# A change to a kernel

A Trainium2 kernel in raw Bass. Each change is traced through the code before it is run; then its result is given, and at the end why.

## The inputs

From the reference program:

~~~python
D_MODEL = 1024
BATCH = 1
SEQ = 256
DEPTH = 2
SSD_HEADS = 16
SSD_HEAD_DIM = 64
D_SSD = SSD_HEADS * SSD_HEAD_DIM
SSD_GROUPS = 2
SSD_STATE = 128
SSD_CONV = 4
SSD_CHUNK = 256
CONV_DIM = D_SSD + 2 * SSD_GROUPS * SSD_STATE
ATT_HEADS = 8
ATT_HEAD_DIM = 128
D_ATT = ATT_HEADS * ATT_HEAD_DIM
IDX_HEADS = 8
IDX_HEAD_DIM = 64
TOPK_MAX = 256
Q_BLOCK = 128
ROPE_THETA = 500000.0
ATT_ROPE_DIM = ATT_HEAD_DIM // 4
IDX_ROPE_DIM = IDX_HEAD_DIM // 4
D_MIX = D_SSD + D_ATT
D_FF = 2816
EPS = 1e-6
MIX_SPLITS = (D_SSD, CONV_DIM, SSD_HEADS, D_ATT, D_ATT, D_ATT,
              IDX_HEADS * IDX_HEAD_DIM, IDX_HEAD_DIM, IDX_HEADS)
SPLIT_POINTS = tuple(int(p) for p in np.cumsum(MIX_SPLITS)[:-1])
D_IN_PROJ = sum(MIX_SPLITS)
GRID_W = 64
CTX_LEN = 256
HEAD_DIM = 64
CONV_W = 512
CONV_K = 31
NA_HEADS = 8
NA_W = NA_HEADS * HEAD_DIM
NA_KH_MAX = 8
NA_KW = 16
NA_QCW = 16
NA_KCW = 32
NA_NCB = GRID_W // NA_QCW
GQA_Q_HEADS = 8
GQA_KV_HEADS = 2
N_BRANCH = 3
NEG = -1e30
def setup_inputs(seed=0):
    out = dict(first_inputs(seed))
    for name, value in second_inputs(seed + 1).items():
        if name != "x":
            out[name + "_2"] = value
    return out
def setup_inputs(seed=0):
    import zlib
    import numpy as np
    out = dict(_drawn_inputs(seed))
    spreads = {}
    factors = {'ssd_norm': 2.9,
     'norm_ffn2': 4.273,
     'final_norm': 2.768,
     'b_mod_2': 4.257,
     'norm1_g_2': 6.229,
     'norm2_g_2': 2.67,
     'conv_b_2': 8.0,
     'conv_ln_g_2': 6.093,
     'conv_ln_b_2': 8.0,
     'na_rpb_2': 8.0,
     'q_norm_g_2': 8.0,
     'k_norm_g_2': 8.0}
    for name, (base, spread) in spreads.items():
        noise = np.random.default_rng([zlib.crc32(name.encode()), seed]).standard_normal(out[name].shape)
        drawn = base * np.exp(spread * noise) if base else spread * noise
        out[name] = jnp.asarray(drawn.astype(out[name].dtype))
    for name, factor in factors.items():
        out[name] = (out[name] * factor).astype(out[name].dtype)
    return out
~~~

## The kernel

This version passes the check below. Parts that the changes do not touch are left out, as marked.

~~~python
from contextlib import ExitStack
import concourse.bass as bass
from concourse import mybir
F32 = mybir.dt.float32
F32R = mybir.dt.float32r
I32 = mybir.dt.int32
ALU = mybir.AluOpType
ACT = mybir.ActivationFunctionType
AX = mybir.AxisListType
P = 128
D = 1024
T = 256
KD = D // P
DEPTH = 2
FF = 2816
# ... lines 16 to 19 left out
SSD_H, SSD_P = 16, 64
# ... lines 21 to 23 left out
ATT_H = 8
TOPK = 64
COL_Z, COL_XBC, COL_DT, COL_QKV, COL_QI, COL_KI = 0, 1024, 2560, 2576, 5648, 6160
N_KW = 72
# ... lines 28 to 35 left out
GRID = 64
# ... lines 37 to 39 left out
NW = 6
SLOT = 2048
PC = 256
# ... lines 43 to 45 left out
NUP = 3
MIX_ORDER = [("xbc", 6), ("dt", 1), ("kw", 1), ("qidx", 2), ("z", 4), ("qkv", 12)]
# ... lines 48 to 56 stand in the diff
TP1 = 6.28125
TP2 = 0.0019350051879882812
TP3 = TWO_PI - TP1 - TP2
ROUND = 12582912.0
class At:
    def __init__(self, const=0, terms=()):
        self.const, self.terms = const, tuple(terms)
# ... lines 64 to 67 left out
    def times(self, m):
        return At(self.const * m, [(r, c * m) for r, c in self.terms])
    def over(self, m):
        assert all(c % m == 0 for _, c in self.terms)
        return At(self.const // m, [(r, c // m) for r, c in self.terms])
    @property
    def val(self):
        v = self.const
# ... lines 76 to 81 stand in the diff
        nonlocal item
        nonlocal thirds
        for i in range(FF_IN_PIECES):
            out.append((name + "_in", i, item + i))
        item += FF_IN_PIECES
        for i in range(FF_OUT_PIECES):
            out.append((name + "_out", i, item + i // 3 if i % 3 == 2 else ("third", thirds + i // 3 * 2 + i % 3)))
# ... lines 89 to 101 stand in the diff
    ff("ffn2")
    return out, item
LAYER1, ITEMS1 = layer_pieces()
PIECES1 = len(LAYER1)
# ... lines 106 to 121 stand in the diff
DVE_START, DVE_CHAIN1, POOL_CHAIN1 = 18, 93, 20
def halves_of(layer):
# ... lines 124 to 127 left out
def layer2_pieces(item, layer):
    out = []
    for name, n in PROJ2:
        for i in range(n):
            out.append((name, i, item + (i | 1 if name == "glu" else i)))
        item += n
    for br in BRANCH2:
        for i in range(4):
            out.append(("gate_" + br, i, item))
            item += 1
        for i in range(2):
            out.append(("branch_" + br, i, item + 1))
# ... lines 140 to 152 left out
PARAMS = {}
def param_rows():
    at = 0
# ... lines 156 to 164 left out
def program(nc, g, out):
    with ExitStack() as ctx:
        address = {}
        def sb(name, cols, dt=F32):
            address[name] = -(-nc.sbuf_base // 32) * 32
            return ctx.enter_context(nc.sbuf_tensor(name, [P, cols], dt))
        def sem(name):
            return ctx.enter_context(nc.semaphore(name))
        ring = sb("ring", NW * SLOT)
        xT = sb("xT", 2 * KD * T)[:, :].rearrange("p (h c t) -> p h c t", h=2, c=KD)
        hT_flat = sb("hT", 2 * KD * T)
        hT = hT_flat[:, :].rearrange("p (h c t) -> p h c t", h=2, c=KD)
        sq_flat = sb("sq", 2 * KD * T)
        sq = sq_flat[:, :].rearrange("p (h c t) -> p h c t", h=2, c=KD)
        R = sb("R", 12288)
        Q = sb("Q", 6144)
        G = sb("G", 3584)
        A2 = sb("A2", 2048)
        gkT = sb("gkT", 512)
        bias_na = sb("bias_na", 2 * T)[:, :].rearrange("p (b j) -> p b j", b=2)
        params = sb("params", PARAM_TILES * P)
        modraw = sb("modraw", DEPTH * 96)
        ident = sb("ident", P)
        ones = sb("ones", P)
        tri = sb("tri", 2 * T)[:, :].rearrange("p (s l) -> p s l", s=2)
        caus = sb("caus", 2 * T)[:, :].rearrange("p (s l) -> p s l", s=2)
        namask = sb("namask", T)
        gain_qk = sb("gain_qk", DEPTH * 2 * HD)[:, :].rearrange("p (l k d) -> p l k d", l=DEPTH, k=2)
# ... lines 193 to 199 stand in the diff
            return G[:, 0:KD * T].rearrange("p (h c t) -> p h c t", h=1, c=KD)
        slots = [ring[:, i * SLOT:(i + 1) * SLOT] for i in range(NW)]
# ... lines 202 to 208 left out
        hid_up, hid_low = [over(name, "R", i * KF * T, KF * T).rearrange("p (c t) -> p c t", c=KF)
                           for i, name in enumerate(("hid_up", "hid_low"))]
# ... lines 211 to 217 stand in the diff
        IW = 648
        idxt = R[:, 9264:9264 + 2 * IW].rearrange("p (s n) -> p s n", s=2)
        qiT = R[:, 10560:10560 + 1024].rearrange("p (c t) -> p c t", c=4)
        kiT = R[:, 11584:11584 + T]
        qkv = Q[:, :].rearrange("p (s n) -> p s n", s=2)
        qT = sq_flat[:, 0:2048].rearrange("p (h t) -> p h t", h=ATT_H)
        kT = sq_flat[:, 2048:4096].rearrange("p (h t) -> p h t", h=ATT_H)
# ... lines 225 to 232 left out
        def sm(i, kind):
            third = G[:, 2048:2560] if kind == "b1" else sq_flat[:, 0:512]
# ... lines 235 to 242 left out
        cin = R[:, 4096:4096 + KC2 * cin_pitch].rearrange("p (c t) -> p c t", c=KC2)
        cout = R[:, 8192:10240].rearrange("p (c t) -> p c t", c=KC2)
        naoT = R[:, 8192:10240].rearrange("p (c t) -> p c t", c=KC2)
        goT = R[:, 10240:12288].rearrange("p (c t) -> p c t", c=KC2)
        lnsq = R[:, 10240:12288].rearrange("p (c t) -> p c t", c=KC2)
# ... lines 248 to 257 left out
        angle = Q[:, 3072:3072 + 256].rearrange("p (i s f) -> p i s f", i=8, s=2)
        rp_raw = Q[:, 4096:4096 + 2 * RPB_C].rearrange("p (s c) -> p s c", s=2)
# ... lines 260 to 266 stand in the diff
        top8 = take(16).rearrange("p (s k) -> p s k", s=2)
        wi = take(16).rearrange("p (s k) -> p s k", s=2)
        dcol = take(16)
        mx, nmx, rsum, rinv = [take(6).rearrange("p (b s) -> p b s", b=3) for _ in range(4)]
# ... lines 271 to 277 stand in the diff
        cos2 = trig2[:, 0:64].rearrange("p (s r f) -> p s r f", s=2, r=2)
        sin2 = trig2[:, 64:128].rearrange("p (s r f) -> p s r f", s=2, r=2)
        freq_row = angle[:, 7, 0, :]
        root = pT[1]
        psum = [ctx.enter_context(nc.psum_tensor(f"bank{i}", [P, 512], F32)) for i in range(8)]
        pair = [(psum[0], psum[1]), (psum[2], psum[3])]
        M = psum[4:8]
        rpb_scratch = nc.dram_tensor("rpb_scratch", (DEPTH * 8 * RPB_R, PADC), F32, kind="Internal").ap()
        def pcol(name, i=0, layer=None, per=0):
            at = PARAMS[name][0] + i
            if layer is None:
                return params[:, at:at + 1]
            v = layer.times(per) + at
            return params[:, bass.ds(v.val, 1)] if v.terms else params[:, v.const:v.const + 1]
        landed = [sem(f"weights_landed{i}") for i in range(NW)]
        gemm_filled = sem("gemm_filled")
        pair_free = [sem("pair_free0"), sem("pair_free1")]
        ident_landed, consts_landed = sem("ident_landed"), sem("consts_landed")
# ... lines 296 to 302 stand in the diff
        sq_ready, ssq_filled, root_ready = sem("sq_ready"), sem("ssq_filled"), sem("root_ready")
# ... lines 304 to 361 left out
        mod = modraw[:, :].rearrange("p (l c v) -> p l c v", l=DEPTH, v=2)
# ... lines 363 to 395 left out
        def woven_before(layer, i, kind):
            what, b, n, part, parts = woven(layer).get(i - 1, (None, 0, 0, 0, 0))
            return (b, n) if what == kind and part == parts - 1 else None
        def filled(eng, item):
            eng.wait_ge(gemm_filled, (item + (FILLED_START + 1)).val)
        def evicted(eng, item):
            eng.wait_ge(pair_free[item.const % 2], (item.over(2) + 2).val)
        def all_evicted(eng, end):
            evicted(eng, end + (-1))
            evicted(eng, end + (-2))
        def piece_of(pos):
            return slots[pos.const % NW], landed[pos.const % NW]
        def apart(eng):
            eng.sem_inc(waits_apart, 1)
# ... lines 410 to 426 left out
        def _(sp):
            def load(pos, src, k, cols, before):
                slot, landed_here = piece_of(pos)
# ... lines 430 to 434 left out
                sp.dma_start(slot[:, 0:k * cols].rearrange("p (k n) -> p k n", k=k), src).then_inc(landed_here, 16)
            def rows(w, l):
                at = w[bass.ds(l.val, 1)] if l.terms else w[l.const:l.const + 1]
                return at.rearrange("a (k p) n -> p (a k) n", p=P)
            def layer1_source(name, i, l):
                if name in ("ffn1_in", "ffn2_in"):
                    w = rows(g["w_" + name], l)
                    at = (i // 2) * PC + (i % 2) * FF
# ... lines 443 to 454 left out
                at, n = {"xbc": (COL_XBC, PC), "dt": (COL_DT, SSD_H), "kw": (COL_KI, N_KW), "qidx": (COL_QI, PC),
# ... lines 456 to 489 left out
            for layer in range(DEPTH):
# ... lines 491 to 493 left out
                for name, i, end in pieces:
                    ends[pos] = ("third", At(end[1])) if isinstance(end, tuple) else At(end)
                    before = ends[pos - NW]
                    if name == "ffn_in":
                        at = (i // 2) * PC + (i % 2) * FF
# ... lines 499 to 515 left out
                    else:
                        at = {"glu": C2_A + (CONV2 if i % 2 == 0 else 0) + (i // 2) * PC - i * PC,
# ... lines 518 to 528 left out
        def _(pool):
# ... lines 530 to 541 left out
            def rotate(x1, x2, cos, sin, tmp, chain, ready):
# ... lines 543 to 546 left out
                chain(pool.tensor_tensor(x1, tmp[0], tmp[1], ALU.subtract))
                return pool.tensor_tensor(x2, tmp[2], tmp[3], ALU.add).then_inc(ready, 1)
# ... lines 549 to 555 stand in the diff
                all_evicted(pool, mix + 10)
                for s in range(2):
# ... lines 558 to 560 left out
                    rotate(v[:, :, 0:8], v[:, :, 8:16], cs_, sn_, tmp, chain, roped_idx)
                    pool.wait_ge(roped_idx, (l.times(4) + (2 * s + 1)).val)
# ... lines 563 to 569 stand in the diff
                    v = qkv[:, s, 0:2048].rearrange("p (h d) -> p h d", h=16)
                    cs_, sn_ = [t[:, s, :].unsqueeze(1).broadcast_to([P, 16, 16]) for t in (cos1, sin1)]
                    rotate(v[:, :, 0:16], v[:, :, 16:32], cs_, sn_, [rope1[:, n] for n in range(4)], chain, roped_qk)
                assert chain.n == POOL_CHAIN1, chain.n
            filled(pool, At((DEPTH - 1) * ITEMS1 + FF2_ITEM))
            pool.dma_start(ctx_stage, g["ctx_2"].rearrange("a (s p) n -> p (a s) n", p=P)).then_inc(ctx_landed, 16)
            chain = Chain(pool, pool_done, At(DEPTH * POOL_CHAIN1))
            item, unit, bias_n, used = ITEM2, UNITS1, 0, 0
            for layer in range(DEPTH):
# ... lines 579 to 581 left out
                all_evicted(pool, At(item))
# ... lines 583 to 606 left out
                def load_bias(n):
                    h, qt = n // 2, n % 2
                    if n >= 2:
                        pool.wait_ge(s_masked, unit + n - 1)
                    for rr in range(2):
                        first = (layer * 8 + h) * RPB_R + RPB_R // 2 - (2 * qt + rr)
                        src = bass.AP(rpb_scratch.tensor, first * PADC, [[1, GRID], [PADC, 4], [1, GRID]])
                        dst = bias_na[rr * GRID:(rr + 1) * GRID, n % 2, :].rearrange("p (a b) -> p a b", a=4)
                        pool.dma_start(dst, src).then_inc(bias_landed[n % 2], 16)
# ... lines 616 to 635 left out
        def _(act):
            act.dma_start(ident[:, :], g["c_ident"]).then_inc(ident_landed, 16)
# ... lines 638 to 640 left out
            for dst, name in ((ones[:, :], "c_ones"), (tri, "c_tri"), (caus, "c_caus"),
                              (namask[:, :], "c_namask"), (trig2[:, :], "c_trig2")):
                act.dma_start(dst, g[name]).then_inc(consts_landed, 16)
# ... lines 644 to 646 left out
            for dst, name in ((dt_bias_r, "dt_bias"), (exp_a, "a_log"), (dskip_r, "d_skip")):
                act.dma_start(dst, g[name].rearrange("l h -> (l h)").partition_broadcast(P))\
                   .then_inc(consts_landed, 16)
            act.dma_start(pos_int, g["positions"].rearrange("a (c p) -> (a c) p", p=P)).then_inc(consts_landed, 16)
# ... lines 651 to 656 stand in the diff
            act.wait_ge(angles_ready, 2)
            act.activation(sin1, angle[:, 2], ACT.Sin).then_inc(trig_ready, 1)
            act.activation(cos1, angle[:, 4], ACT.Sin).then_inc(trig_ready, 1)
            def item_done(first):
                return lambda i: evicted(act, first + i)
# ... lines 662 to 671 left out
            def split_up(f, p):
                slot, landed_here = piece_of(f.pos + p)
                act.wait_ge(landed_here, ((f.pos + p).over(NW).times(16) + 16).val)
                n = f.width(p)
                act.activation(uppers[p.const % NUP][:, 0:n], slot[:, 0:n], ACT.Copy).then_inc(up_ready, 1)
# ... lines 677 to 713 left out
            def take_item(it, dsts, func=ACT.Copy):
                for n, (dst, src) in enumerate(dsts):
                    ins = act.activation(dst, src, func)
                    if n == len(dsts) - 1:
                        ins.then_inc(pair_free[it.const % 2], 1)
            def banks(it):
                return pair[it.const % 2]
            def token_halves(bank):
                return bank[:, :].rearrange("p (s n) -> p s n", s=2)
# ... lines 723 to 736 left out
            def out_unit(u0, i, dst, rows_, n):
                act.wait_ge(o_filled, (u0 + (i + 1)).val)
                act.activation(dst, M[3][rows_, 0:n], ACT.Copy).then_inc(o_ready, 1)
            with act.Fori(0, DEPTH) as lr:
                l = layer_base(lr)
                items, poss = l.times(ITEMS1), l.times(PIECES1)
# ... lines 743 to 750 left out
                mix = items + MIX_ITEM
                squares(norm + 1, 1, item_done(mix + (-4)))
                for i in range(6):
                    it = mix + i
                    filled(act, it)
                    take_item(it, [(xraw[:, 2 * i + b, 3:3 + T], banks(it)[b][:, 0:T]) for b in range(2)])
                it = mix + 7
                filled(act, it)
                kw = banks(it)[0][:, 0:2 * N_KW].rearrange("p (s n) -> p s n", s=2)
                take_item(it, [(idxt[:, :, 512:576], kw[:, :, 0:64]), (idxt[:, :, 640:648], kw[:, :, 64:72])])
# ... lines 761 to 764 left out
                for i in range(2):
                    it = mix + (8 + i)
                    filled(act, it)
                    take_item(it, [(idxt[:, :, PC * i:PC * (i + 1)], token_halves(banks(it)[0]))])
                act.wait_ge(rp_stored, 16)
                for i in range(4):
                    it = mix + (10 + i)
                    filled(act, it)
                    take_item(it, [(zT[:, 2 * i + b, :], banks(it)[b][:, 0:T]) for b in range(2)], ACT.Silu)
# ... lines 774 to 791 stand in the diff
                    act.activation(dst, src.rearrange("p (c t) -> p c t", c=2) if w == 512 else src, ACT.Copy)\
                       .then_inc(idxT_ready, 1)
                for u in range(8):
                    act.wait_ge(logit_filled, (l.times(8) + (u + 1)).val)
                    if u >= 2:
                        act.wait_ge(score_step, (l.times(16) + 2 * (u - 1)).val)
                    for e in range(2):
# ... lines 799 to 806 stand in the diff
                    act.activation(xtok[:, s, 512 * q:512 * (q + 1)], M[(n + 1) % 4][:, :], ACT.Copy)\
                       .then_inc(xtok_ready, 1)
                for h in range(SSD_H + 2):
# ... lines 810 to 819 stand in the diff
                       .then_inc(ysq_ready, 1)
# ... lines 821 to 824 left out
                for j in range(8):
                    act.wait_ge(qkT_filled, (l.times(8) + (j + 1)).val)
                    dst = (qT if j < 4 else kT)[:, 2 * (j % 4):2 * (j % 4) + 2, :]
                    act.activation(dst, M[(j + 3) % 4][:, :].rearrange("p (h t) -> p h t", h=2), ACT.Copy)\
                       .then_inc(qkT_ready, 1)
                u0 = l.times(ATT_H)
# ... lines 831 to 838 stand in the diff
                        out_unit(u0, i - 3, yaT[:, i - 3, :], slice(0, P), T)
                f = SplitFFN(l.times(2) + 1, items + FF2_ITEM, poss + FF2_PIECE)
                squares(norm + 2, 1, item_done(items + (FF2_ITEM - 4)), f)
                ffn(f)
            squares(At(3 * DEPTH), 1, item_done(At(ITEM2 - 4)))
            item, pos, unit = ITEM2, PIECE2, UNITS1
            n_norm = 3 * DEPTH + 1
            def shift(scaled, layer, base, nh):
                for c in range(KD):
                    for hf in range(nh):
                        act.wait_ge(h_scaled, scaled * KD + c + 1)
                        ins = act.activation(hT[:, hf, c, :], hT[:, hf, c, :], ACT.Identity,
                                             bias=mod[:, layer, base + c, hf:hf + 1])
                    ins.then_inc(h_ready, 1)
            for layer in range(DEPTH):
# ... lines 854 to 942 left out
                for i in range(len(units) + 4):
# ... lines 944 to 947 left out
                    if 3 <= i < len(units) + 3:
                        kind, h, qt = units[i - 3]
                        dst = naoT if kind.startswith("na") else goT
# ... lines 951 to 967 left out
        def _(pe):
            pe.sem_inc(gemm_filled, FILLED_START)
# ... lines 970 to 972 left out
            def start_item(it):
                pe.wait_ge(pair_free[it.const % 2], (it.over(2) + 1).val)
                return pair[it.const % 2]
            def arrived(pos):
                slot, landed_here = piece_of(pos)
                pe.wait_ge(landed_here, (pos.over(NW).times(16) + 16).val)
                return slot
# ... lines 980 to 993 left out
            def glu_pieces(item, pos, nh, n_pairs):
                def one(it, ps):
                    w = [arrived(ps), arrived(ps + 1)]
                    for j in range(2):
                        bank = start_item(it + j)
# ... lines 999 to 1002 left out
                        mm.then_inc(gemm_filled, 1)
# ... lines 1004 to 1009 left out
            def ffn(f, h_before):
                def one(p):
                    it = f.item + p
                    bank = start_item(it)
# ... lines 1014 to 1022 left out
                    mm.then_inc(gemm_filled, 1)
# ... lines 1024 to 1030 left out
                for p in range(FF_IN_PIECES, FF_PIECES):
                    n, third = divmod(p - FF_IN_PIECES, 3)
                    it = f.item + (FF_IN_PIECES + n)
                    bank = start_item(it) if third == 0 else pair[it.const % 2]
# ... lines 1035 to 1044 left out
                    mm.then_inc(gemm_filled if third == 2 else third_used, 1)
            def form_b(it, w, rhs, cols, n_k, nT, first=0, part=0, parts=1):
                bank = start_item(it) if part == 0 else pair[it.const % 2]
# ... lines 1048 to 1052 left out
                if part == parts - 1:
                    mm.then_inc(gemm_filled, 1)
            def form_a(it, w, cols, n_tiles):
                bank = start_item(it)
                for s in range(n_tiles):
                    o = bank[s // 2][:, cols * (s % 2):cols * (s % 2 + 1)]
                    for k in range(KD):
                        mm = pe.matmul(o, hT[:, s // 2, k, 128 * (s % 2):128 * (s % 2 + 1)],
                                       w[:, k * cols:(k + 1) * cols], start=k == 0, stop=k == KD - 1)
                mm.then_inc(gemm_filled, 1)
            def attention(u0, units, s_mm, o_mm, after=None):
                n = len(units)
                for i in range(n + 3):
                    if i < n:
                        kind, h, qt = units[i]
                        if i >= 2:
                            pe.wait_ge(s_masked, (u0 + (i - 1)).val)
                        s_mm(M[i % 2], kind, h, qt).then_inc(s_filled, 1)
                    if after:
                        after(i)
                    if 2 <= i < n + 2:
                        j = i - 2
                        kind, two = units[j][0], units[j][0] not in ("na", "g")
# ... lines 1076 to 1082 left out
                    if i >= 3:
                        j = i - 3
                        kind, h, qt = units[j]
# ... lines 1086 to 1088 left out
                        o_mm(M[3], pT[j % 2], kind, h, qt).then_inc(o_filled, 1)
            pe.wait_ge(x_landed, 16)
            pe.wait_ge(ident_landed, 16)
            turned(stage)
            pe.wait_ge(params_landed, 16 * len(param_dmas()))
            for n in range(PARAM_TILES):
# ... lines 1095 to 1097 left out
                mm = pe.transpose(M[n // 4][:, 128 * (n % 4):128 * (n % 4) + rows_], prow[0:rows_, n, :],
                                  ident[0:rows_, 0:rows_])
                if n in (3, 4):
                    mm.then_inc(small_filled, 1)
            pe.wait_ge(x_ready, 6)
# ... lines 1103 to 1108 stand in the diff
                sum_squares(norm, 1)
                ffn(SplitFFN(l.times(2), items, poss), norm.times(KD))
                sum_squares(norm + 1, 1)
                pe.wait_ge(h_ready, ((norm + 1).times(KD) + KD).val)
                mix = items + MIX_ITEM
                n = 0
                for name, count in MIX_ORDER[:-1]:
                    for i in range(count):
                        w = arrived(poss + (MIX_PIECE + n))
                        if name in ("xbc", "z"):
                            form_b(mix + n, w, lambda k: hT[:, 0, k, :], PC, KD, T)
# ... lines 1120 to 1146 stand in the diff
                        c, s = 2 * n + q // 2, q % 2
                        mm = pe.transpose(M[n][:, 128 * q:128 * (q + 1)], idxt[:, s, 128 * c:128 * (c + 1)],
                                          ident[:, :])
                    mm.then_inc(idxT_filled, 1)
                for u in range(8):
# ... lines 1152 to 1156 left out
                    for e in range(2):
                        r = slice(HD * e, HD * (e + 1))
# ... lines 1159 to 1166 stand in the diff
                pe.matmul(M[0][:, 16:32], tri[:, 0, 128:256], adt[:, 0, :], start=True, stop=False)
                pe.matmul(M[0][:, 16:32], tri[:, 1, 128:256], adt[:, 1, :], start=False, stop=True)\
                  .then_inc(cs_filled, 1)
                pe.wait_ge(xconv_ready, (l.times(KC1) + KD).val)
                for n in range(4):
# ... lines 1172 to 1174 left out
                    for c in range(4):
                        mm = pe.transpose(M[(n + 1) % 4][:, 128 * c:128 * (c + 1)],
                                          xconv[:, 4 * q + c, 128 * s:128 * (s + 1)], ident[:, :])
# ... lines 1178 to 1185 left out
                for i in range(SSD_H + 1):
                    if i < SSD_H:
# ... lines 1188 to 1190 left out
                        if i >= 2:
                            pe.wait_ge(seg_ready, (l.times(SSD_H) + (i - 1)).val)
                        bank = M[i % 2]
                        pe.matmul(bank[:, 0:T], adt[:, 0, i:i + 1].to_broadcast([P, P]), tri[:, 0, :],
# ... lines 1195 to 1204 stand in the diff
                        if h >= 2:
                            pe.wait_ge(y_evicted, (l.times(SSD_H) + (h - 1)).val)
                        bank, c = M[2 + h % 2], h // 2
                        pe.matmul(bank[:, 0:T], xtok[:, 0, 128 * c:128 * (c + 1)], mt[h % 2][:, 0:T],
                                  start=True, stop=False)
                        pe.matmul(bank[:, 128:T], xtok[:, 1, 128 * c:128 * (c + 1)], mt[h % 2][:, T:384],
# ... lines 1211 to 1218 left out
                for j in range(8):
                    if j >= 4:
                        pe.wait_ge(qkT_ready, (l.times(8) + (j - 3)).val)
                    for q in range(4):
                        c, s = 2 * j + q // 2, q % 2
                        mm = pe.transpose(M[(j + 3) % 4][:, 128 * q:128 * (q + 1)], qkv[:, s, 128 * c:128 * (c + 1)],
                                          ident[:, :])
                    mm.then_inc(qkT_filled, 1)
                pe.wait_ge(qkT_ready, (l.times(8) + 8).val)
                def s_mm(bank, kind, h, qt):
                    for s in range(2):
                        mm = pe.matmul(bank[:, T * s:T * (s + 1)], qT[:, h, 128 * s:128 * (s + 1)], kT[:, h, :],
                                       start=True, stop=True)
                    return mm
                def o_mm(bank, probs, kind, h, qt):
                    for s in range(2):
                        mm = pe.matmul(bank[:, 0:T], qkv[:, s, 2 * D + 128 * h:2 * D + 128 * (h + 1)],
# ... lines 1236 to 1243 stand in the diff
                        mixer_output(MIXO_AT_UNITS.index(i), ysT)
                attention(l.times(ATT_H), [("b1", h, 0) for h in range(ATT_H)], s_mm, o_mm, between)
                pe.wait_ge(o_ready, (l.times(ATT_H) + ATT_H).val)
# ... lines 1247 to 1249 left out
                ffn(SplitFFN(l.times(2) + 1, items + FF2_ITEM, poss + FF2_PIECE), (norm + 2).times(KD))
# ... lines 1251 to 1254 left out
            item, pos, unit = ITEM2, PIECE2, UNITS1
            n_norm, n_h = 3 * DEPTH + 1, 3 * DEPTH
            for layer in range(DEPTH):
# ... lines 1258 to 1332 left out
                def between(i):
                    if i not in woven(layer):
                        return
                    what, b, n, part, parts = woven(layer)[i]
                    if what == "gate":
                        gates(b, n, part, parts)
                    else:
                        pe.wait_ge(o_ready, unit + len(units) // 2)
# ... lines 1341 to 1343 left out
                pe.wait_ge(o_ready, unit)
# ... lines 1345 to 1347 left out
                for i in range(4):
                    form_b(At(br + 24 + i), arrived(At(brp + 18 + i)), lambda k: y2[:, k, 0:nT], PC, KD, nT)
# ... lines 1350 to 1358 left out
            for n in range(4):
                s, q = n // 2, n % 2
                for c in range(4):
                    mm = pe.transpose(M[n][:, 128 * c:128 * (c + 1)], hT[:, 0, 4 * q + c, 128 * s:128 * (s + 1)],
                                      ident[:, :])
                mm.then_inc(outT_filled, 1)
        @block.vector
# ... lines 1366 to 1371 stand in the diff
                   .then_inc(x_ready, 2)
# ... lines 1373 to 1384 left out
            for k, quarter in ((1, 0.0), (3, 0.25)):
                start(dve.tensor_scalar(angle[:, k], angle[:, 0], 1 / TWO_PI, quarter, ALU.mult, ALU.add))
            start.settle()
            for k in (1, 3):
                start(dve.tensor_scalar(angle[:, k], angle[:, k], ROUND, None, ALU.add))
# ... lines 1390 to 1408 left out
            dve.wait_ge(cc_ready, 1)
# ... lines 1410 to 1420 left out
            def split_low(f, p):
                slot, _ = piece_of(f.pos + p)
# ... lines 1423 to 1426 left out
            def ffn(f, norm_n, gain, chain, residual_gain, half=0, shift=None):
# ... lines 1428 to 1464 left out
                with dve.Fori(0, full) as r:
                    for j in range(NW):
                        def chunk(v, b, n):
                            at = v[:, bass.ds(r * NW + (j - 1 + b), n), :]
# ... lines 1469 to 1497 left out
            def mask_unit(u0, i, kind, chain, bias_n=None):
                b, buf = i % 3, sm(i, kind)
                bank = M[i % 2]
# ... lines 1501 to 1514 left out
                else:
                    dve.tensor_scalar(buf, bank[:, :], HD_SCALE, None, ALU.mult).then_inc(s_masked, 1)
# ... lines 1517 to 1534 left out
            with dve.Fori(0, DEPTH) as lr:
                l = layer_base(lr)
                items, poss, norm = l.times(ITEMS1), l.times(PIECES1), l.times(3)
# ... lines 1538 to 1541 left out
                mix = items + MIX_ITEM
# ... lines 1543 to 1566 left out
                dve.tensor_tensor(dtr, pair[it.const % 2][0][:, 0:32].rearrange("p (s h) -> p s h", s=2),
                                  head_rows(dt_bias_r), ALU.add).then_inc(pair_free[it.const % 2], 1)
# ... lines 1569 to 1580 left out
                for u in range(8):
                    s = u // 4
                    dve.wait_ge(relu_ready, (l.times(8) + (u + 1)).val)
                    for e in range(2):
# ... lines 1585 to 1587 left out
                        dve.scalar_tensor_tensor(out=score[:, s, :], in0=relu_buf[:, u % 2, T * e:T * (e + 1)],
                                                 scalar=wi[:, s, h:h + 1],
                                                 in1=score[:, s, :] if h else caus[:, s, :], op0=ALU.mult,
                                                 op1=ALU.add).then_inc(score_step, 1)
# ... lines 1592 to 1690 left out
            for layer in range(DEPTH):
                for c, name in ((8, "norm1_g_2"), (32, "norm2_g_2")):
                    at = PARAMS[name][0] + KD * layer
# ... lines 1694 to 1696 left out
            item, unit, bias_n = ITEM2, UNITS1, 0
            glu0, pos = 0, PIECE2
            n_norm = 3 * DEPTH + 1
            for layer in range(DEPTH):
# ... lines 1701 to 1712 left out
                for k in range(TAPS2):
                    if k:
                        chain.settle()
                    for c in range(KC2):
                        src = bass.AP(R, 4096 + c * cin_pitch + k, [[12288, P], [HALO + T, nh], [1, T]])
                        dst = cout[:, c, 0:nT].rearrange("p (h t) -> p h t", h=nh)
# ... lines 1719 to 1832 left out
~~~

## The check

Each version is built for the chip and then run in the instruction-level simulator with its race detector on. The run must end, and the outputs must be finite and agree with the reference within bounds. A version can fail by a data race, a semaphore race, a deadlock, NaN or inf, wrong values, a read of memory that it has not written, or a refusal by the build. The simulator fills memory that was never written with NaN and refuses most reads of bytes that still belong to an earlier tile.

## Change 1, to the kernel above

~~~diff
--- before.py
+++ after.py
@@ -48,9 +48,9 @@
 MIX_IN_PIECES = sum(n for _, n in MIX_ORDER)
 MIX_OUT_PIECES = 8
 BEFORE_QKV = MIX_IN_PIECES - 12
-MOD_ITEMS = 6
-MOD_PIECES = 4 * MOD_ITEMS
-MOD_ALL_ITEMS = 2 * MOD_ITEMS
+MOD_PIECES = 24
+MOD_TURNS = MOD_PIECES // 4
+MOD_W = 32
 THIRDS = 8
 FILLED_START = 4
 TWO_PI = 6.283185307179586
@@ -76,6 +76,26 @@
         for r, c in self.terms:
             v = r * c + v
         return v
+QKV_AT = [("logit", 2), ("logit", 5)] + [("head", i) for i in (0, 1, 2, 4, 5, 6, 8, 10, 12, 13)]
+MOD_AT = [("logit", u) for u in (0, 1, 3, 4, 6, 7)] + [("head", i) for i in range(SSD_H)] + [("unit", 0), ("unit", 1)]
+LAST_TURN_AT = ("unit", 3)
+def mix_fills():
+    out = {}
+    slots = [("logit", u) for u in range(8)] + [("head", i) for i in range(SSD_H)] + [("unit", i) for i in range(ATT_H)]
+    for slot in slots:
+        fills = out.setdefault(slot, [])
+        if slot in QKV_AT:
+            fills.append(("qkv", QKV_AT.index(slot)))
+        if slot in MOD_AT:
+            n = MOD_AT.index(slot)
+            fills.append(("mod", n))
+            if n >= 4 and n % 4 == 1:
+                fills.append(("turn", n // 4 - 1))
+        if slot == LAST_TURN_AT:
+            fills.append(("turn", MOD_TURNS - 1))
+    return out
+FILLS = mix_fills()
+assert len(QKV_AT) == 12 and len(MOD_AT) == MOD_PIECES
 def layer_pieces():
     out, item, thirds = [], 0, 0
     def ff(name):
@@ -89,13 +109,15 @@
         item += FF_OUT_PIECES // 3
         thirds += THIRDS
     ff("ffn1")
-    for name, n in MIX_ORDER:
+    for name, n in MIX_ORDER[:-1]:
         for i in range(n):
             out.append((name, i, item))
             item += 1
-    for i in range(MOD_PIECES):
-        out.append(("mod", i, item + i // 4 * 2))
-    item += MOD_ALL_ITEMS
+    for fills in FILLS.values():
+        for what, i in fills:
+            if what != "turn":
+                out.append((what, i, item))
+            item += 1
     for i in range(MIX_OUT_PIECES):
         out.append(("mix_out", i, item + i))
     item += MIX_OUT_PIECES
@@ -106,16 +128,24 @@
 assert PIECES1 % NW == 0 and ITEMS1 % 2 == 0
 MIX_ITEM = FF_IN_PIECES + FF_OUT_PIECES // 3
 MIX_PIECE = FF_IN_PIECES + FF_OUT_PIECES
-MOD_ITEM, MOD_PIECE = MIX_ITEM + MIX_IN_PIECES, MIX_PIECE + MIX_IN_PIECES
-MIXO_ITEM, MIXO_PIECE = MOD_ITEM + MOD_ALL_ITEMS, MOD_PIECE + MOD_PIECES
+MIXO_ITEM = MIX_ITEM + MIX_IN_PIECES + MOD_PIECES + MOD_TURNS
+MIXO_PIECE = MIX_PIECE + MIX_IN_PIECES + MOD_PIECES
+def fill_tables():
+    item_of, piece_of_fill = {}, {}
+    item, piece = MIX_ITEM + BEFORE_QKV, MIX_PIECE + BEFORE_QKV
+    for fills in FILLS.values():
+        for fill in fills:
+            item_of[fill] = item
+            item += 1
+            if fill[0] != "turn":
+                piece_of_fill[fill] = piece
+                piece += 1
+    assert item == MIXO_ITEM and piece == MIXO_PIECE
+    return item_of, piece_of_fill
+FILL_ITEM, FILL_PIECE = fill_tables()
 FF2_ITEM, FF2_PIECE = MIXO_ITEM + MIX_OUT_PIECES, MIXO_PIECE + MIX_OUT_PIECES
 PROJ2 = [("glu", 4), ("gkv", 1), ("gq", 2), ("nak", 2), ("naq", 2), ("nav", 2)]
 BRANCH2 = ["a", "b", "c"]
-QKV_AT_LOGITS = (2, 5)
-QKV_AT_HEADS = tuple(range(10))
-MOD_AT_HEADS = tuple(range(10, 17))
-MOD_AT_UNITS = tuple(range(5))
-assert len(MOD_AT_HEADS) + len(MOD_AT_UNITS) == MOD_ALL_ITEMS
 MIXO_AT_UNITS = (4, 5, 6, 7)
 TOPK_AT_HEADS = tuple(range(1, 1 + TOPK // 8))
 N_CONSTS = 12
@@ -193,7 +223,7 @@
         rows16 = sb("rows16", 6 * SSD_H)
         trig1 = sb("trig1", 4 * 16)
         trig2 = sb("trig2", 4 * 32)
-        small = sb("small", 320)
+        small = sb("small", 568)
         def squares_of(nh):
             if nh == 2:
                 return sq
@@ -211,7 +241,7 @@
         hid_whole = R[:, KF * T:2 * KF * T].rearrange("p (c t) -> p c t", c=KF)
         XP = 260
         xraw = R[:, 0:KC1 * XP].rearrange("p (c t) -> p c t", c=KC1)
-        mod_rows = R[0:2, 0:1024]
+        mod_rows = [R[:, 1024 * i:1024 * (i + 1)] for i in range(2)]
         xconv = R[:, 3120:3120 + KC1 * T].rearrange("p (c t) -> p c t", c=KC1)
         xtok = R[:, 6192:6192 + 2 * D].rearrange("p (s n) -> p s n", s=2)
         cbm = R[:, 8240:8240 + 1024].rearrange("p (g s l) -> p g s l", g=2, s=2)
@@ -260,7 +290,7 @@
         rp_pad = Q[:, 3584:3584 + 2 * PADC].rearrange("p (s n) -> p s n", s=2)
         def take(n):
             take.at += n
-            assert take.at <= 320
+            assert take.at <= 568
             return small[:, take.at - n:take.at]
         take.at = 0
         dtr, dte, dt, adt, cs = [take(32).rearrange("p (s h) -> p s h", s=2) for _ in range(5)]
@@ -271,7 +301,8 @@
         gss = take(40).rearrange("p (s h) -> p s h", s=4)
         pos_col = take(2)
         eps_col = take(1)
-        cc = take(16).rearrange("p (c v) -> p c v", v=2)
+        cc = take(KD * MOD_W).rearrange("p (c v) -> p c v", v=MOD_W)
+        mod_sum = take(2)
         dt_bias_r, exp_a, dskip_r = [rows16[:, 32 * i:32 * (i + 1)] for i in range(3)]
         cos1 = trig1[:, 0:32].rearrange("p (s f) -> p s f", s=2)
         sin1 = trig1[:, 32:64].rearrange("p (s f) -> p s f", s=2)
@@ -296,7 +327,7 @@
         params_landed = sem("params_landed")
         pos_float, small_filled, params_ready = sem("pos_float"), sem("small_filled"), sem("params_ready")
         trig_ready, angles_ready = sem("trig_ready"), sem("angles_ready")
-        cc_ready = sem("cc_ready")
+        cc_ready, cc_zeroed, mod_sum_ready = sem("cc_ready"), sem("cc_zeroed"), sem("mod_sum_ready")
         x_landed, ctx_landed = sem("x_landed"), sem("ctx_landed")
         stage_free = sem("stage_free")
         x_turned, x_ready, ctx_ready = sem("x_turned"), sem("x_ready"), sem("ctx_ready")
@@ -549,7 +580,8 @@
             with pool.Fori(0, DEPTH) as lr:
                 l = layer_base(lr)
                 chain = Chain(pool, pool_done, l.times(POOL_CHAIN1))
-                mix = l.times(ITEMS1) + MIX_ITEM
+                items = l.times(ITEMS1)
+                mix = items + MIX_ITEM
                 all_evicted(pool, mix)
                 apart(pool)
                 pool.memset(xraw[:, :, 0:TAPS1 - 1], 0.0).then_inc(pad_ready, 1)
@@ -563,7 +595,7 @@
                     chain.settle()
                     apart(pool)
                     pool.tensor_copy(idxt[:, s, 576:640], idxt[:, s, 512:576]).then_inc(roped_idx, 1)
-                all_evicted(pool, mix + (BEFORE_QKV + 8))
+                all_evicted(pool, items + (FILL_ITEM["qkv", 7] + 1))
                 for s in range(2):
                     if s:
                         pool.wait_ge(roped_qk, (l.times(2) + 1).val)
@@ -651,6 +683,7 @@
             act.wait_ge(consts_landed, 16 * N_CONSTS)
             act.activation(exp_a, exp_a, ACT.Exp).then_inc(cc_ready, 1)
             act.wait_ge(params_ready, 3)
+            act.wait_ge(cc_zeroed, 1)
             for v, name in enumerate(("c_2", "c_ctx_2")):
                 at = PARAMS[name][0]
                 act.activation(cc[:, :, v], params[:, at:at + KD], ACT.Silu).then_inc(cc_ready, 1)
@@ -774,18 +807,18 @@
                     for c in range(3 * i, 3 * i + 3):
                         act.wait_ge(conv_ready, (l.times(KC1) + (c + 1)).val)
                         act.activation(xconv[:, c, :], xconv[:, c, :], ACT.Silu).then_inc(xconv_ready, 1)
-                def take_qkv(n):
-                    it = mix + (BEFORE_QKV + n)
-                    filled(act, it)
-                    take_item(it, [(qkv[:, :, PC * n:PC * (n + 1)], token_halves(banks(it)[0]))])
-                def take_mod(n):
-                    it = items + (MOD_ITEM + n)
-                    filled(act, it)
-                    if n % 2:
-                        dst = modraw[:, bass.ds(l.times(96).val + 16 * (n // 2), 16)]
-                        take_item(it, [(dst, banks(it)[0][:, 0:16])])
-                    else:
-                        take_item(it, [(mod_rows[:, 512 * b:512 * (b + 1)], banks(it)[b][0:2, :]) for b in range(2)])
+                def take_fills(kind, i):
+                    for what, n in FILLS.get((kind, i), ()):
+                        it = items + FILL_ITEM[what, n]
+                        filled(act, it)
+                        if what == "qkv":
+                            take_item(it, [(qkv[:, :, PC * n:PC * (n + 1)], token_halves(banks(it)[0]))])
+                        elif what == "mod":
+                            take_item(it, [(mod_rows[n // 4 % 2][:, PC * (n % 4):PC * (n % 4 + 1)],
+                                            banks(it)[0][:, 0:PC])])
+                        else:
+                            dst = modraw[:, bass.ds(l.times(96).val + 16 * n, 16)]
+                            take_item(it, [(dst, banks(it)[0][:, 0:16])])
                 for n, (dst, w) in enumerate(((qiT[:, 0:2, :], 512), (qiT[:, 2:4, :], 512), (kiT, T))):
                     act.wait_ge(idxT_filled, (l.times(3) + (n + 1)).val)
                     src = M[n][:, 0:w]
@@ -799,8 +832,8 @@
                         ins = act.activation(relu_buf[:, u % 2, T * e:T * (e + 1)], M[2 * e + u % 2][:, 0:T], ACT.Relu,
                                              scale=IDX_SCALE)
                     ins.then_inc(relu_ready, 1)
-                    if u - 1 in QKV_AT_LOGITS:
-                        take_qkv(QKV_AT_LOGITS.index(u - 1))
+                    take_fills("logit", u - 1)
+                take_fills("logit", 7)
                 for n in range(4):
                     s, q = n // 2, n % 2
                     act.wait_ge(xtok_filled, (l.times(4) + (n + 1)).val)
@@ -810,10 +843,7 @@
                     if h < SSD_H:
                         act.wait_ge(seg_ready, (l.times(SSD_H) + (h + 1)).val)
                         act.activation(seg[h % 2], seg[h % 2], ACT.Exp).then_inc(decay_ready, 1)
-                    if h - 1 in QKV_AT_HEADS:
-                        take_qkv(len(QKV_AT_LOGITS) + QKV_AT_HEADS.index(h - 1))
-                    if h - 1 in MOD_AT_HEADS:
-                        take_mod(MOD_AT_HEADS.index(h - 1))
+                    take_fills("head", h - 1)
                 for gr in range(2):
                     act.wait_ge(y_gated, (l.times(KD) + 4 * (gr + 1)).val)
                     act.activation(zT[:, 4 * gr:4 * gr + 4, :], ysT[:, 4 * gr:4 * gr + 4, :], ACT.Square)\
@@ -831,8 +861,7 @@
                 for i in range(ATT_H + 3):
                     if i < ATT_H:
                         exp_unit(u0, i, "b1")
-                    if i - 1 in MOD_AT_UNITS:
-                        take_mod(len(MOD_AT_HEADS) + MOD_AT_UNITS.index(i - 1))
+                    take_fills("unit", i - 1)
                     if 2 <= i < ATT_H + 2:
                         turn_unit(u0, i - 2)
                     if i >= 3:
@@ -1103,6 +1132,7 @@
             pe.wait_ge(pos_float, 1)
             pe.transpose(M[2][:, 0:2], pos_row, ident[0:2, 0:2]).then_inc(small_filled, 1)
             pe.wait_ge(cc_ready, 3)
+            pe.wait_ge(mod_sum_ready, 1)
             with pe.Fori(0, DEPTH) as lr:
                 l = layer_base(lr)
                 items, poss, norm = l.times(ITEMS1), l.times(PIECES1), l.times(3)
@@ -1120,27 +1150,30 @@
                         else:
                             form_a(mix + n, w, {"dt": SSD_H, "kw": N_KW}.get(name, PC), 2)
                         n += 1
-                def qkv_columns(n):
-                    form_a(mix + (BEFORE_QKV + n), arrived(poss + (MIX_PIECE + BEFORE_QKV + n)), PC, 2)
                 def mixer_output(n, src):
                     form_b(items + (MIXO_ITEM + n), arrived(poss + (MIXO_PIECE + n)), lambda k: src[:, k, :], PC, KD, T)
-                def modulation(n):
-                    it = items + (MOD_ITEM + n)
-                    m, turn = divmod(n, 2)
-                    bank = start_item(it)
-                    if turn:
-                        evicted(pe, it + (-1))
-                        apart(pe)
-                        for c in range(8):
-                            mm = pe.transpose(bank[0][:, 2 * c:2 * c + 2], mod_rows[:, 128 * c:128 * (c + 1)],
-                                              ident[0:2, 0:2])
-                    else:
-                        for q in range(4):
-                            w = arrived(poss + (MOD_PIECE + 4 * m + q))
+                def fill(kind, i):
+                    for what, n in FILLS.get((kind, i), ()):
+                        it = items + FILL_ITEM[what, n]
+                        if what == "qkv":
+                            form_a(it, arrived(poss + FILL_PIECE[what, n]), PC, 2)
+                        elif what == "mod":
+                            w = arrived(poss + FILL_PIECE[what, n])
+                            bank = start_item(it)[0]
                             for k in range(KD):
-                                mm = pe.matmul(bank[q // 2][0:2, PC * (q % 2):PC * (q % 2 + 1)], cc[:, k, :],
-                                               w[:, k * PC:(k + 1) * PC], start=k == 0, stop=k == KD - 1)
-                    mm.then_inc(gemm_filled, 1)
+                                j = MOD_W * (k % 4)
+                                mm = pe.matmul(bank[j:j + MOD_W, 0:PC], cc[:, k, :], w[:, k * PC:(k + 1) * PC],
+                                               start=k < 4, stop=k >= 4)
+                            mm.then_inc(gemm_filled, 1)
+                        else:
+                            evicted(pe, items + FILL_ITEM["mod", 4 * n + 3])
+                            apart(pe)
+                            bank = start_item(it)[0]
+                            for c in range(8):
+                                mm = pe.matmul(bank[:, 2 * c:2 * c + 2],
+                                               mod_rows[n % 2][:, 128 * c:128 * (c + 1)], mod_sum,
+                                               start=True, stop=True)
+                            mm.then_inc(gemm_filled, 1)
                 pe.wait_ge(roped_idx, (l.times(4) + 4).val)
                 for n in range(3):
                     for q in range(4 if n < 2 else 2):
@@ -1159,8 +1192,7 @@
                         mm = pe.matmul(M[2 * e + u % 2][:, 0:T], qiT[r, c, 128 * s:128 * (s + 1)], kiT[r, :],
                                        start=True, stop=True)
                     mm.then_inc(logit_filled, 1)
-                    if u in QKV_AT_LOGITS:
-                        qkv_columns(QKV_AT_LOGITS.index(u))
+                    fill("logit", u)
                 pe.wait_ge(relu_ready, (l.times(8) + 8).val)
                 pe.wait_ge(adt_ready, (l + 1).val)
                 pe.matmul(M[0][:, 0:16], tri[:, 0, 0:128], adt[:, 0, :], start=True, stop=True)
@@ -1195,10 +1227,7 @@
                                   start=True, stop=False)
                         pe.matmul(bank[:, 128:T], adt[:, 1, i:i + 1].to_broadcast([P, P]), tri[:, 1, 128:T],
                                   start=False, stop=True).then_inc(csrow_filled, 1)
-                    if i in QKV_AT_HEADS:
-                        qkv_columns(len(QKV_AT_LOGITS) + QKV_AT_HEADS.index(i))
-                    if i in MOD_AT_HEADS:
-                        modulation(MOD_AT_HEADS.index(i))
+                    fill("head", i)
                     if i >= 1:
                         h = i - 1
                         pe.wait_ge(mt_ready, (l.times(SSD_H) + (h + 1)).val)
@@ -1236,8 +1265,7 @@
                                        probs[:, T * s:T * (s + 1)], start=s == 0, stop=s == 1)
                     return mm
                 def between(i):
-                    if i in MOD_AT_UNITS:
-                        modulation(len(MOD_AT_HEADS) + MOD_AT_UNITS.index(i))
+                    fill("unit", i)
                     if i in MIXO_AT_UNITS:
                         if i == MIXO_AT_UNITS[0]:
                             pe.wait_ge(ys_ready, (l + 1).val)
@@ -1366,6 +1394,10 @@
         def _(dve):
             start = Chain(dve, dve_done)
             start(dve.memset(eps_col, EPS))
+            dve.memset(cc, 0.0).then_inc(cc_zeroed, 1)
+            dve.wait_ge(ident_landed, 16)
+            dve.tensor_reduce(mod_sum, ident[:, :].rearrange("p (j v) -> p v j", v=MOD_W)[:, 0:2, :], AX.X, ALU.add)\
+               .then_inc(mod_sum_ready, 1)
             for j in range(4):
                 dve.wait_ge(x_turned, j + 1)
                 dve.tensor_copy(xT[:, 0, 2 * j:2 * j + 2, :], M[j][:, :].rearrange("p (c t) -> p c t", c=2))\
~~~

### Trace

**1. Inventory, in diff order.**
- Constants: `MOD_PIECES = 24`, `MOD_TURNS = 6`, `MOD_W = 32`.
- New tables `QKV_AT`, `MOD_AT`, `FILLS`, `FILL_ITEM`, `FILL_PIECE`. `layer_pieces` interleaves qkv, mod and turn; the MIXO offsets are rebuilt.
- `small` grows from 320 to 568 columns. `mod_rows` becomes two [128,1024] buffers in `R[:, 0:2048]`. `cc` becomes [128,8,32]; `mod_sum` [128,2] is new.
- Semaphores `cc_zeroed` and `mod_sum_ready` are new.
- Pool waits on `FILL_ITEM["qkv", 7] + 1`. ACT waits for `cc_zeroed` and runs `take_fills`. PE waits for `mod_sum_ready` and runs `fill`. DVE zeroes `cc` and reduces `ident`.

**2. Counts.** The fills are 12 + 24 + 6 = 42 items and 36 pieces. The start is `MIX_ITEM + BEFORE_QKV`, with BEFORE_QKV = 6+1+1+2+4 = 14. So the end is MIX_ITEM + 56, and `MIX_IN_PIECES + MOD_PIECES + MOD_TURNS` = 26+24+6 = 56. Pieces: 14+36 = 50 = 26+24. The old layer had 26+12 = 38 items here, so ITEMS1 rises by 18 and stays even. PIECES1 is unchanged. Every `const % 2` and `% NW` after the mixer keeps its value.

**3. Order of fills.**
- Logits: mod0; mod1; qkv0; mod2; mod3; qkv1; mod4; mod5 with turn0.
- Heads: h0 qkv2, mod6; h1 qkv3, mod7; h2 qkv4, mod8; h3 mod9, turn1; … h6 qkv7, mod12; … h13 qkv11, mod19; h14 mod20; h15 mod21, turn4.
- Units: u0 mod22; u1 mod23; u3 turn5.

PE and ACT both walk `FILLS` in this order, and `layer_pieces` uses it too. Mixer output starts at unit 4, after turn5. Item numbers therefore match the `gemm_filled` order.

**4. Can PE and ACT wait on each other?** `start_item` needs the item two earlier evicted.
- Logit 7: mod5 needs qkv1, which ACT takes at u=6; turn0 needs mod4, taken at u=7, and mod3, taken at u=5. These need `logit_filled` up to 8, incremented before `fill("logit", 7)`. ACT then takes mod5 and turn0 in `take_fills("logit", 7)`.
- Head 0: qkv2 needs mod5 and mod6 needs turn0. Both come from that call.
- Head 1: qkv3 needs qkv2, taken by ACT at h=1 after `seg_ready` 2. `csrow_filled` for head 1 is issued before `fill("head", 1)`. This is tighter than before: ACT must reach h=i while PE stands in head i. DVE's head loop is left out; the printed prerequisites (csrow i, and y matmuls up to head i−2) are already issued by PE.
- Head 15: turn4 needs mod20 by pair order and mod19 by `evicted`, taken at h=15 and h=14. Head 15's own fills are taken at h=16, without a seg wait.
- Unit 3: turn5 needs mod23, taken at ACT i=2, whose scores PE has issued. Mixer item 1 needs turn5, which ACT takes at i=4 after unit 4's scores; those precede `between(4)`.

No printed cycle appears.

**5. Early writes over `xraw`.** `xraw` covers `R[:, 0:3120]`; mod0 now overwrites it during the logits. Is the convolution finished? ACT's earlier loop waits `conv_ready` for c = 0..11 before reaching the logits, ahead of `take_fills("logit", 0)` in program order. The conv body is left out, but `conv_ready` gates ACT's in-place Silu of each finished channel. `xconv` begins at 3120, `xtok` at 6192, so neither meets 0:2048. Some view lines are left out; among the printed views nothing else lies there during this period. The wider footprint is the largest unseen risk.

**6. Reuse of the two row buffers.** Does turn0 see four complete pieces? It waits for mod3's eviction. Mods 0–2 are earlier ACT instructions; the Trainium skill's PSUM page says ScalarE's queue is strict FIFO, and the increment fires on completion. For reuse, mod8 overwrites buffer 0, but ACT first waits for mod8's `gemm_filled`, which follows turn0's last matmul. The TensorE page says matmuls complete in program order. The FFN's hidden buffers over R come after turn5 in the same count.

**7. The packed matmul.** j runs 0, 32, 64, 96, 0, 32, 64, 96. Each output is 32 partitions × 256 fp32 in one bank, with starts at k=0..3. Does the start at j=32 destroy j=0's partial? The PSUM page confines a start's clearing to the bank × written quadrants, so four groups in distinct quadrants stay independent; k=4..7 add. Stationary 128×32 at a column offset that is a multiple of 32 is a legal tile. All 128 partitions of columns 0:256 are written, so ACT's full read is defined.

**8. The turn's arithmetic.** `mod_sum[p,v]` sums `ident[p, 32j+v]` over j, giving 1 where p % 32 = v. The matmul yields, at partition m, the sum of the four partial rows for v. That is the old transposed value, in columns 2c+v, and 8×2 = 16 columns per turn match `16 * n`. Rows v ≥ 2 are zero, because `cc` is zeroed and weights are finite; no NaN enters.

**9. Setup order.** DVE memset → `cc_zeroed` → ACT Silu writes → `cc_ready` 3 → PE: the zeros are ordered transitively. DVE waits for `ident_landed` 16 before the reduce; PE waits for `mod_sum_ready`. Neither added DVE instruction goes through `start`, so the DVE_START count holds. Both destinations are fresh columns of `small`.

**10. Space.** `take` needs at most 320+240+2 = 562 ≤ 568. In columns: ring through A2 is 48640; gkT and bias_na give 49664; five parameter tiles (the last increment is at n = 4) 50304; modraw 50496; ident and ones 50752; tri and caus 51776; namask and gain_qk 52288; rows16 and trigs 52576; small 53144. That is 212576 bytes against about 212,800. It fits with about 200 bytes left, and each size is a multiple of 32.

**11. qkv readers.** Pool's wait on qkv7 covers qkv0–6 through ACT order, all the q and k columns. The v columns end with qkv11 at head 13; mod20 has its parity, so PE's `start_item` there already requires its eviction before any unit.

**12. Forecast.** No printed line gives a fault. The riskiest access is mod0's write into `R[:, 0:256]` over `xraw`, closed by ACT's earlier `conv_ready` waits. Residual risks are the left-out views over R and the thin space margin. A pass is expected.

Verdict before the run: it passes the check (chance of passing: 80 in 100).

### Result

The version passed the check. It also gave the right result on a Trainium2 chip.

## Why change 1 passed

A near version deadlocked:

~~~text
DeadlockException: Deadlock detected!
simulate(): machine quiescent with 8 timeline(s) still parked — deadlock:
  Core 0: PE waits for ACT, ACT waits for DVE, DVE waits for PE.
  The program has branches, so an instruction said to be still to come may never run.
  Core 0: PE is stuck at I-6603 (EventSemaphore, just before kernel.py:1173): pair_free1 (Sem108) is 28 and must be >= 29. ACT I-2450 (Activation, kernel.py:749) adds 1 on each pass of its loop, and ACT is stuck in that loop at I-2712; 107 more instructions would add to it.
[cut]
~~~

From that version to this one:

~~~diff
--- before.py
+++ after.py
@@ -77,5 +77,5 @@
             v = r * c + v
         return v
-QKV_AT = [("logit", 2), ("logit", 5)] + [("head", i) for i in (0, 1, 2, 3, 4, 5, 7, 9, 11, 13)]
+QKV_AT = [("logit", 2), ("logit", 5)] + [("head", i) for i in (0, 1, 2, 4, 5, 6, 8, 10, 12, 13)]
 MOD_AT = [("logit", u) for u in (0, 1, 3, 4, 6, 7)] + [("head", i) for i in range(SSD_H)] + [("unit", 0), ("unit", 1)]
 LAST_TURN_AT = ("unit", 3)
@@ -1167,7 +1167,7 @@
                             mm.then_inc(gemm_filled, 1)
                         else:
-                            bank = start_item(it)[0]
                             evicted(pe, items + FILL_ITEM["mod", 4 * n + 3])
                             apart(pe)
+                            bank = start_item(it)[0]
                             for c in range(8):
                                 mm = pe.matmul(bank[:, 2 * c:2 * c + 2],
~~~

The change could most easily have broken in the pair rotation between PE and ACT. `start_item` lets a fill start only once the item two before it is evicted. ACT evicts head i's fills at h = i+1, and for h below 16 it does so after its `seg_ready` wait. So each slot of heads 0 to 14 may hold at most two items. This rule comes from the printed code, given that DVE raises `seg_ready` for a head only after PE's matmuls for that head.

`QKV_AT` keeps to it. Turns 1 to 4 fall at heads 3, 7, 11 and 15, and its heads 0, 1, 2, 4, 5, 6, 8, 10, 12, 13 avoid all four. At head 3 the items are mod9 and turn1. Turn1 needs mod8, which ACT takes at h = 3, and that head's row-sum matmuls are already issued.

The near version put qkv5 in head 3 too: qkv5, mod9, turn1. Deriving 22 and 12 FFN pieces from FF, PC and `THIRDS` makes them items 55, 56 and 57. `start_item(57)` asks `pair_free1` for 28 + 1 = 29, and the message shows 28, so qkv5 (55) was not evicted. ACT takes it at h = 4, after `seg_ready`. That waits on DVE, and DVE waits on PE's head 4 matmuls: the cycle in the message. DVE's loop is left out; the message says only that ACT waits for DVE and DVE for PE, and `seg_ready` and head 4 are read from the order of the printed code. The other hunk only swaps the two waits before a turn, which would leave the wait for qkv5 in place.

The correct result on the chip is reported separately.

The trace in hindsight. The forecast was right. Step 4 decided it: it asked whether PE and ACT could wait on each other and used the two-earlier rule. It ran heads 0, 1 and 15 but not head 3, 7 or 11, where turns also fall, and it never stated the limit of two items per slot. Step 5 rested on left-out views over R and the unseen convolution body, step 4 on DVE's left-out head loop, and step 10 guessed five parameter tiles. The passing run settles these doubts for the check. Step 12 named the `xraw` overwrite as riskiest, while the near version broke at the schedule of step 4.

To carry over. When fills that rotate through two PSUM pairs are placed in slots of a loop, count the items in every slot, turns included, and check that the item two earlier is evicted without needing work the producer issues only after that slot.
